# A change to a kernel

A Trainium2 kernel in raw Bass for eight cores. Each change is traced through the code before it is run; then its result is given, and at the end why.

## The inputs

From the reference program:

~~~python
D_MODEL = 1024
BATCH = 8
SEQ = 2048
DEPTH = 1
DEC_BATCH = 128
DEC_SEQ = 8
PAST_LEN = 16384
PAGE_SIZE = 128
D_CONV = D_MODEL
CONV_WIDTH = 3
POOL_WINDOWS = (2, 4, 8, 16)
N_POOL_GROUPS = len(POOL_WINDOWS)
D_POOL = D_MODEL
POOL_GROUP = D_POOL // N_POOL_GROUPS
POOL_BUF = max(POOL_WINDOWS) - 1
D_FF = 4 * D_MODEL
D_IN_ALL = 3 * D_CONV + D_POOL + 2 * D_MODEL
EPS = 1e-6
kernel_name = "gated_conv_pool_hybrid_step"
def setup_inputs(seed: int = 0) -> dict:
    key = jax.random.key(seed)
    ks = jax.random.split(key, 16)
    n = jax.random.normal
    f32 = jnp.float32
    return {
        "x_prompt": n(ks[0], (BATCH, SEQ, D_MODEL), f32),
        "x_sample": n(ks[1], (DEC_BATCH, DEC_SEQ, D_MODEL), f32),
        "state_conv": n(ks[2], (DEPTH, DEC_BATCH, CONV_WIDTH - 1, D_CONV), f32),
        "state_pool": n(ks[3], (DEPTH, DEC_BATCH, POOL_BUF, D_POOL), f32),
        "g_pre_mix": 1.0 + 0.05 * n(ks[4], (DEPTH, D_MODEL), f32),
        "w_in": n(ks[5], (DEPTH, D_MODEL, D_IN_ALL), f32) * D_MODEL ** -0.5,
        "b_gate": 0.1 * n(ks[6], (DEPTH, 2 * D_MODEL), f32),
        "w_conv": n(ks[7], (DEPTH, CONV_WIDTH, D_CONV), f32) * CONV_WIDTH ** -0.5,
        "w_out_conv": n(ks[8], (DEPTH, D_CONV, D_MODEL), f32) * D_CONV ** -0.5,
        "w_pool_group": n(ks[9], (DEPTH, N_POOL_GROUPS, POOL_GROUP, POOL_GROUP), f32) * POOL_GROUP ** -0.5,
        "pool_scale": 1.0 + 0.05 * n(ks[10], (DEPTH, D_POOL), f32),
        "w_o": n(ks[11], (DEPTH, D_MODEL, D_MODEL), f32) * D_MODEL ** -0.5,
        "g_post_mix": 1.0 + 0.05 * n(ks[12], (DEPTH, D_MODEL), f32),
        "g_pre_mlp": 1.0 + 0.05 * n(ks[13], (DEPTH, D_MODEL), f32),
        "w_up": n(ks[14], (DEPTH, D_MODEL, D_FF), f32) * D_MODEL ** -0.5,
        "w_down": n(ks[15], (DEPTH, D_FF, D_MODEL), f32) * D_FF ** -0.5,
        "g_post_mlp": 1.0 + 0.05 * n(jax.random.fold_in(key, 99), (DEPTH, D_MODEL), f32),
    }
~~~

## The kernel

This version passes the check below. Parts that the changes do not touch are left out, as marked.

~~~python
import numpy as np
from contextlib import ExitStack
import concourse.bass as bass
import concourse.mybir as mybir
from concourse.bass_utils import run_bass_kernel_spmd
F32 = mybir.dt.float32
BF16 = mybir.dt.bfloat16
ALU = mybir.AluOpType
AF = mybir.ActivationFunctionType
SZ = {F32: 4, BF16: 2}
D = 1024
KC = 8
DFF = 4096
EPS = 1e-6
NCORES = 8
POOL_W = (2, 4, 8, 16)
def _prod(xs):
    r = 1
    for x in xs:
        r *= int(x)
    return r
class _Op:
    __slots__ = ("eng", "fn", "deps", "signal", "pos", "dma", "name", "sig", "wait_val")
    def __init__(self, eng, fn, name):
        self.eng = eng
        self.fn = fn
        self.deps = set()
        self.signal = True
        self.pos = None
        self.dma = None
        self.name = name
        self.sig = None
        self.wait_val = None
class Prog:
    ENG = ("pe", "act", "dve", "pool", "sp")
    def __init__(self, nc):
        self.nc = nc
        self.engs = {"pe": nc.tensor, "act": nc.scalar, "dve": nc.vector,
                     "pool": nc.gpsimd, "sp": nc.sync}
        self.streams = {e: [] for e in self.ENG}
        self.recs = {}
        self.dma_cnt = {}
        self.out_dmas = []
# ... lines 44 to 56 left out
        def rec(base, ds):
            if not ds:
                return [(base, base + esz)]
            inner = esz + sum((c - 1) * s_ for s_, c in ds[1:])
            s0, c0 = ds[0]
            if s0 >= 2 * inner and c0 <= 32:
                out = []
                for i in range(c0):
                    out += rec(base + i * s0, ds[1:])
                return out
            return [(base, base + esz + sum((c - 1) * s_ for s_, c in ds))]
# ... lines 68 to 71 left out
    def _acc(self, op, ap, is_write):
        iv = self._iv(ap)
        if iv is None:
            return
        key, ivs, p0, p1 = iv
        if key == "PS":
            ivs = sorted({(b * 2048, b * 2048 + 2048) for lo, hi in ivs for b in range(lo // 2048, (hi - 1) // 2048 + 1)})
            p0, p1 = 0, 128
        for (lo, hi) in ivs:
            self._acc1(op, key, lo, hi, p0, p1, is_write)
    def _acc1(self, op, key, lo, hi, p0, p1, is_write):
# ... lines 83 to 99 left out
        self.recs[key] = new
    def add(self, eng, fn, reads=(), writes=(), signal=True, name="", dma=None):
        op = _Op(eng, fn, name)
        op.signal = signal
        op.dma = dma
        for ap in reads:
            if ap is not None and not isinstance(ap, (int, float)):
                self._acc(op, ap, False)
        for ap in writes:
            self._acc(op, ap, True)
        op.pos = len(self.streams[eng])
        self.streams[eng].append(op)
        return op
    def dma(self, q, out, in_, semkey, name="", is_output=False, deps=(), **kw):
        cnt = self.dma_cnt.get(semkey, 0) + 16
        self.dma_cnt[semkey] = cnt
        op = self.add(q, lambda e: e.dma_start(out=out, in_=in_, **kw), reads=[in_], writes=[out],
                      name=name, dma=(semkey, cnt))
        op.deps.update(deps)
        if is_output:
            self.out_dmas.append(op)
        return op
    def mm(self, out, lhsT, rhs, start, stop, signal=None, chain=False):
        sig = stop if signal is None else signal
        kw = dict(skip_group_check=True) if chain else {}
        return self.add("pe", lambda e: e.matmul(out, lhsT, rhs, start=start, stop=stop, **kw),
                        reads=[lhsT, rhs], writes=[out], signal=sig, name="mm")
    def tr(self, out, in_, ident, signal=True):
        return self.add("pe", lambda e: e.transpose(out, in_, ident), reads=[in_, ident], writes=[out],
                        signal=signal, name="tr")
    def act(self, out, in_, func, bias=None, scale=None, accum_out=None, name="act"):
        kw = {}
        if bias is not None:
            kw["bias"] = bias
        if scale is not None:
            kw["scale"] = scale
        if accum_out is not None:
            kw["accum_out"] = accum_out
        rd = [in_] + [x for x in (bias, scale) if x is not None and not isinstance(x, (int, float))]
        wr = [out] + ([accum_out] if accum_out is not None else [])
        return self.add("act", lambda e: e.activation(out, in_, func, **kw), reads=rd, writes=wr, name=name)
    def tt(self, eng, out, in0, in1, op, name="tt"):
        return self.add(eng, lambda e: e.tensor_tensor(out, in0, in1, op), reads=[in0, in1], writes=[out], name=name)
    def ts(self, eng, out, in0, s1, s2, op0, op1=None, name="ts"):
        rd = [in0] + [x for x in (s1, s2) if x is not None and not isinstance(x, (int, float))]
        if op1 is None:
            return self.add(eng, lambda e: e.tensor_scalar(out, in0, s1, s2, op0), reads=rd, writes=[out], name=name)
        return self.add(eng, lambda e: e.tensor_scalar(out, in0, s1, s2, op0, op1), reads=rd, writes=[out], name=name)
    def stt(self, eng, out, in0, scalar, in1, op0, op1, name="stt"):
        rd = [in0, in1] + ([scalar] if not isinstance(scalar, (int, float)) else [])
        return self.add(eng, lambda e: e.scalar_tensor_tensor(out, in0, scalar, in1, op0, op1),
                        reads=rd, writes=[out], name=name)
    def copy(self, eng, out, in_, name="copy"):
        if eng == "act":
            return self.act(out, in_, AF.Identity, name=name)
        return self.add(eng, lambda e: e.tensor_copy(out, in_), reads=[in_], writes=[out], name=name)
    def memset(self, eng, out, val, name="memset"):
        return self.add(eng, lambda e: e.memset(out, val), writes=[out], name=name)
    def emit(self, stack):
        nc = self.nc
        sems = {}
        for e in ("pe", "act", "dve", "pool"):
            sems[e] = stack.enter_context(nc.semaphore("s_" + e))
        for k in self.dma_cnt:
            sems[("dma", k)] = stack.enter_context(nc.semaphore("d_" + str(k)))
        fin = _Op("sp", None, "final")
        fin.deps = set(self.out_dmas)
# ... lines 167 to 180 left out
        for e in self.ENG:
            eng = self.engs[e]
            waited = {}
            for op in self.streams[e]:
                need = {}
                for d in op.deps:
# ... lines 187 to 189 left out
                    else:
# ... lines 191 to 194 left out
                        assert val is not None, (d.name, op.name)
                    if waited.get(key, 0) >= val:
                        continue
                    if need.get(key, 0) < val:
# ... lines 199 to 206 left out
                        ins.then_inc(sems[("dma", op.dma[0])], 16)
# ... lines 208 to 224 left out
T = 2176
NP = 2048
NT = 17
TGS = [(0, 512, "p"), (512, 512, "p"), (1024, 512, "p"), (1536, 512, "p"), (2048, 128, "s")]
HTG = [(0, 1), (2, 3, 4)]
HBASE = [0, 1024]
NSEQ = 16
O_H = 0
O_A = 34816
O_PL = O_A + 18432
O_T = O_PL + 9216
O_SPT = O_T + 24832
O_M = O_SPT + 7680
O_S = O_M + 18432
AR_BYTES = 210112
NCH = 33
O_W = 138432
LOW = 8
O_WPG = O_W + NCH * 2048
class Weights:
    def __init__(self, steps, loads):
        first, last = {}, {}
        for s, st in enumerate(steps):
            for key in st["w"]:
                first.setdefault(key, s)
                last[key] = s
        busy = [len(steps)] * LOW + [-1] * (NCH - LOW)
        self.window = {}
        self.at = {}
        for key in sorted(first, key=lambda k: first[k]):
            n, early = loads[key]["n"], loads[key].get("early", -1)
            best = None
            at = loads[key].get("at")
            for c in range(0, NCH - n + 1) if at is None else (at,):
                cand = (max(busy[c:c + n]), c)
# ... lines 260 to 263 left out
            self.window[key] = c
            self.at.setdefault(max(when + 1, early, 0), []).append((first[key], key))
            for i in range(c, c + n):
                busy[i] = last[key]
        for s in self.at:
            self.at[s].sort(key=lambda x: x[0])
def build_program():
    nc = bass.Bass("TRN2", target_bir_lowering=False)
    P = Prog(nc)
    def din(name, shape):
        return nc.dram_tensor(name, list(shape), F32, kind="ExternalInput").ap()
    def dout(name, shape):
        return nc.dram_tensor(name, list(shape), F32, kind="ExternalOutput").ap()
    x_p = din("x_p", [NP, D])
    x_s = din("x_s", [128, D])
    st_conv = din("st_conv", [128, KC, 32])
    st_pool = din("st_pool", [128, KC, 240])
    consts = din("consts", [128, 64])
    g_post_mix = din("g_post_mix", [D])
    g_pre_mlp = din("g_pre_mlp", [D])
    g_post_mlp = din("g_post_mlp", [D])
    w_a = din("w_a", [8, 128, 3, 1024])
    w_u = din("w_u", [4, 128, 2, 1024])
    w_m = din("w_m", [8, 128, 3, 1024])
    w_pg = din("w_pg", [128, 2048])
    w_o = din("w_o", [2, 128, 4096])
    w_up3 = din("w_up3", [8, 128, 3072])
    w_up1 = din("w_up1", [8, 128, 1024])
    w_dn = din("w_dn", [4, 4, 128, 2048])
    y_p = dout("y_p", [NP, D])
    y_s = dout("y_s", [128, D])
# ... lines 295 to 298 left out
    x1_d = nc.dram_tensor("x1_d", [NT, 128, D], F32, kind="Internal").ap()
    def xsrc(i):
        return x_p[i * 128:(i + 1) * 128, :] if i < 16 else x_s[:, :]
    def ydst(i):
        return y_p[i * 128:(i + 1) * 128, :] if i < 16 else y_s[:, :]
    stack = ExitStack()
    with stack:
        sb = lambda name, shape, dt: stack.enter_context(nc.sbuf_tensor(name, shape, dt))
        AR = sb("AR", [128, AR_BYTES // 2], BF16)
        IDB = sb("IDB", [128, 128], BF16)
        CS = sb("CS", [128, 72], F32)
        STT_ = sb("STAT", [128, 64], F32)
        ZO = sb("ZO", [128, KC, 2], F32)
        UO = sb("UO", [128, KC, 15], F32)
        SCT = sb("SCT", [128, KC, 32], F32)
        FAC = sb("FAC", [128, 5, 16], F32)
        PS = stack.enter_context(nc.psum_tensor("PS", [128, 8, 512], F32))
        def arv(off, dt, shape):
            return _view(AR, off, dt, shape)
        HH = [arv(O_H, BF16, [KC, 1024]), arv(O_H + 16384, BF16, [KC, 1152])]
        WPG = arv(O_WPG, BF16, [4, 2, 256])
        def hk(k, a, b):
            hf = 0 if a < 1024 else 1
            return HH[hf][:, k, a - HBASE[hf]:b - HBASE[hf]]
        def h_tile(i):
            hf = 0 if i < 8 else 1
            l = i * 128 - HBASE[hf]
            return HH[hf][:, :, l:l + 128]
# ... lines 327 to 330 left out
        def cs(col, n=1):
            return CS[:, col:col + n]
        stat_ctr = [0]
        def stat():
            i = stat_ctr[0] % 63
            stat_ctr[0] += 1
            return STT_[:, i:i + 1]
        clock = [0]
        bank_used = [0] * 8
        def touch(b):
            clock[0] += 1
            bank_used[b] = clock[0]
        def bank():
            b = min((i for i in range(8) if i not in held), key=lambda i: bank_used[i])
            touch(b)
            return b
        held = set()
        def grab():
            b = bank()
            held.add(b)
            return b
        def drop(b):
            held.discard(b)
            touch(b)
        def bank2():
            b = min(range(0, 8, 2), key=lambda i: max(bank_used[i], bank_used[i + 1]))
            touch(b)
            touch(b + 1)
            return b
        def pair(b):
            return bass.AP(PS, b * 512, [[4096, 128], [1, D]])
        ctr = {}
        def rot(key, n):
            i = ctr.get(key, 0) % n
            ctr[key] = ctr.get(key, 0) + 1
            return i
        def rstd_from(ss):
            P.act(ss, ss, AF.Sqrt, bias=cs(C_EPS), scale=1.0 / D, name="sqrt")
            P.add("dve", lambda e: e.reciprocal(ss, ss), reads=[ss], writes=[ss], name="rstd")
            return ss
        def bcast(v):
            return bass.AP(v.tensor, 0, [[0, 128], [1, D]])
        steps = []
        loads = {}
        def step(w, fn):
            steps.append({"w": w, "f": fn})
        XS = [arv(O_M + i * 4096, F32, [D]) for i in range(11)]
        Z = [arv(O_T + i * 4112, F32, [1028]) for i in range(2)]
        ZX = arv(O_SPT, F32, [1028])
        ZSX = [arv(O_T + 8224 + i * 640, F32, [16, 10]) for i in range(2)]
        XV = [arv(O_T + 9504 + i * 2048, F32, [512]) for i in range(2)]
        TCV = [arv(O_T + 13600 + i * 2048, F32, [512]) for i in range(2)]
        XN = [arv(O_T + 17696 + i * 2048, BF16, [D]) for i in range(3)]
        UC = [arv(O_T + i * 2112, F32, [527]) for i in range(3)]
        S1 = [arv(O_T + 6336 + i * 2048, F32, [512]) for i in range(2)]
        S2 = [arv(O_T + 10432 + i * 2048, F32, [512]) for i in range(2)]
        USX = [arv(O_T + 14528 + i * 1472, F32, [16, 23]) for i in range(2)]
        TMPC = arv(O_T + 17472, F32, [16])
        PB = arv(O_T + 17536, F32, [527])
        QB = arv(O_T + 19648, F32, [527])
        PSX = arv(O_T + 21760, F32, [16, 23])
        QSX = arv(O_T + 23232, F32, [16, 23])
        SPT = arv(O_SPT, F32, [KC, 240])
        o = O_S + 5376
        XR_, MT_, HN_ = [], [], []
        XR_.append([arv(o + i * 4096, F32, [D]) for i in range(3)])
        MT_.append([o + 12288, O_S])
        HN_.append([arv(o + 24576 + i * 2048, BF16, [D]) for i in range(5)])
        GPM = arv(o + 16384, F32, [D])
        GPL = arv(o + 20480, F32, [D])
        XR_.append([arv(b_, F32, [D]) for b_ in (143360, 147456, 76992, 81088, 85184, 55296)])
        MT_.append([68800, O_S])
        HN_.append([arv(b_, BF16, [D]) for b_ in (89280, 91328, 72896, 74944)])
        assert o + 24576 + 5 * 2048 <= O_W + LOW * 2048
        def chunk(key, c):
            base = O_W + (W.window[key] + c) * 2048
            return arv(base, BF16, [KC, 128])
        def block(key):
            return arv(O_W + W.window[key] * 2048, BF16, [KC, 512])
        P.dma("act", CS[:, 0:64], consts, "const")
        xload = {}
        def load_x(i, deps=()):
            xload[i] = P.dma("sp", XS[i % 11], xsrc(i), "x%d" % (i % 11), name="xload", deps=deps)
        IDF = arv(O_T + 9504, F32, [128])
        P.memset("pool", IDF, 0.0)
        P.add("pool", lambda e: e.affine_select(out=IDF, in_=IDF, compare_op=ALU.not_equal, fill=1.0, base=0,
                                                pattern=[[-1, 128]], channel_multiplier=1),
              reads=[IDF], writes=[IDF], name="ident")
        P.add("pool", lambda e: e.iota(FAC[:, 4, :], pattern=[[1, 16]], base=1, channel_multiplier=0,
                                       allow_small_or_imprecise_dtypes=True),
              writes=[FAC[:, 4, :]], name="iota")
        P.memset("dve", cs(C_EPS), EPS)
        P.act(STT_[:, 63:64], cs(C_EPS), AF.Sqrt, name="act_table_warm")
        P.copy("dve", IDB[:, :], IDF)
        def late_setup():
            for g, w in enumerate(POOL_W):
                P.ts("dve", FAC[:, g, :], FAC[:, 4, :], float(w), None, ALU.min)
                P.add("dve", lambda e, g=g: e.reciprocal(FAC[:, g, :], FAC[:, g, :]),
                      reads=[FAC[:, g, :]], writes=[FAC[:, g, :]], name="recip")
                P.ts("dve", FAC[:, g, :], FAC[:, g, :], float(w), None, ALU.mult)
                P.ts("dve", cs(C_PS + 2 * g, 2), cs(C_PS + 2 * g, 2), 1.0 / w, None, ALU.mult)
            P.dma("sp", SCT[:, :, :], st_conv, "stc", name="stload")
        def to_hT(src, i, gcol):
            b = bank()
            pb = PS[:, b, :].bitcast(BF16)
            for k in range(KC):
                P.tr(pb[:, k * 128:(k + 1) * 128], src[:, k * 128:(k + 1) * 128], IDB[:, :], signal=(k == KC - 1))
            gb = bass.AP(CS, gcol, [[72, 128], [1, KC], [0, 128]])
            P.tt("dve", h_tile(i), pb.rearrange("p (k t) -> p k t", t=128), gb, ALU.mult,
                 name="evacT")
            touch(b)
        def x_norm(i, eng="dve"):
            x = XS[i % 11]
            ss = stat()
            P.act(XN[i % 3], x, AF.Square, accum_out=ss, name="sq")
            rstd_from(ss)
            P.ts(eng, XN[i % 3], x, ss, None, ALU.mult, name="xn")
        def x_tr(i):
            to_hT(XN[i % 3], i, C_GM)
        for h in range(2):
            for j in range(8):
                if h == 0:
                    for c in range(3):
                        loads[("a", h, j, c)] = dict(n=1, early=max(0, min(j - 1, 3)) if j > 2 else 0)
                else:
                    loads[("a", h, j)] = dict(n=3)
        def a_keys(h, j):
            return [("a", h, j, c) for c in range(3)] if h == 0 else [("a", h, j)]
        def a_mm(j, tg, banks, cols=None, cset=(0, 1, 2)):
            h = 0 if tg < 2 else 1
            c0, n, kind = TGS[tg]
            lo, hi = cols or (0, n)
            for c in cset:
                wt = chunk(("a", 0, j, c), 0) if h == 0 else chunk(("a", h, j), c)
                for k in range(KC):
                    P.mm(PS[:, banks[c], lo:hi], wt[:, k, :], hk(k, c0 + lo, c0 + hi), start=(k == 0), stop=(k == KC - 1))
        def a_ew(j, tg, banks):
# ... lines 468 to 473 left out
            if kind == "p":
# ... lines 475 to 477 left out
                v = lambda ap: ap[:, 0:n]
                dst = ApT[:, j, l0:l0 + n]
                if tg == 2:
                    P.copy("act", zb[:, 0:2], ZO[:, j, :])
            else:
# ... lines 483 to 485 left out
                v = lambda ap: ap[:, 0:n].rearrange("p (s t) -> p s t", t=8)
                dst = ApT[:, j, l0:l0 + n].rearrange("p (s t) -> p s t", t=8)
                P.copy("act", zb[:, :, 0:2], SCT[:, j, :].rearrange("p (s t) -> p s t", t=2))
            P.copy("act", v(xv), v(PS[:, bxv, :]), name="xv")
            P.tt("dve", zsl(2, 2 + nn), v(PS[:, bcg, :]), v(xv), ALU.mult, name="z")
            P.act(v(tcv), zsl(0, nn), AF.Identity, scale=cs(C_WC + j), name="cv0")
            P.stt("dve", v(tcv), zsl(1, 1 + nn), cs(C_WC + 8 + j), v(tcv), ALU.mult, ALU.add, name="cv1")
# ... lines 493 to 498 left out
            elif tg in (1, 3):
                P.copy("act", ZO[:, j, :], zb[:, 1024:1026])
        def a_unit(j, tg, pre=(), post=()):
            def f():
                for fn in pre:
                    fn()
                banks = (bank(), bank(), bank())
                a_mm(j, tg, banks)
                a_ew(j, tg, banks)
                for fn in post:
                    fn()
            step(a_keys(0 if tg < 2 else 1, j), f)
        def warm(n):
            b = bank()
            wide = bass.AP(IDB, 0, [[128, 128], [0, 4], [1, 128]])
            for i in range(n):
                P.mm(PS[:, b, :].rearrange("p (a t) -> p a t", t=128), IDB[:, :], wide, start=True, stop=True,
                     signal=(i == n - 1))
        def head():
# ... lines 518 to 529 left out
            a_mm(0, 0, bk, (0, 128), (1,))
            x_tr(3)
            a_mm(0, 0, bk, (128, 256), (1,))
            a_mm(0, 0, bk, (256, 384), (1,))
# ... lines 534 to 537 left out
        def head2():
            bk = (bank(), bank(), bank())
            a_mm(1, 0, bk)
            x_norm(4, "pool")
            a_ew(1, 0, bk)
            x_norm(5, "pool")
        step(a_keys(0, 1), head2)
        def head3():
            bk = (bank(), bank(), bank())
            a_mm(2, 0, bk)
            x_tr(4)
            x_tr(5)
            x_norm(6, "pool")
            a_ew(2, 0, bk)
            x_norm(7, "pool")
        step(a_keys(0, 2), head3)
        def head4():
            bk = [(bank(), bank(), bank()) for _ in range(2)]
            for s in range(4):
                for j in range(2):
                    a_mm(j, 1, bk[j], (s * 128, s * 128 + 128))
                if s < 2:
                    x_tr(6 + s)
            for j in range(2):
                a_ew(j, 1, bk[j])
        step(a_keys(0, 0) + a_keys(0, 1), head4)
        a_unit(2, 1)
        order = [(j, tg) for j in range(3, 8) for tg in (0, 1)]
        x_at = {}
        for n_ in range(9):
            x_at[n_] = (8 + n_,)
        for n_, (j, tg) in enumerate(order):
            pre, post = [], []
            for i in x_at.get(n_, ()):
                pre.append(lambda i=i: x_norm(i))
                if i + 3 < NT:
                    pre.append(lambda i=i: load_x(i + 3))
            for i in x_at.get(n_ - 1, ()):
                post.append(lambda i=i: x_tr(i))
            if n_ == 1:
                post.append(late_setup)
            a_unit(j, tg, pre, post)
        for h in range(2):
            for g in range(4):
                loads[("u", h, g)] = dict(n=2, early=3)
            for m in range(8):
                loads[("m", h, m)] = dict(n=3, early=3)
        prev_uc = {}
        def u_unit(j, tg):
            h = 0 if tg < 2 else 1
            c0, n, kind = TGS[tg]
# ... lines 589 to 609 left out
            else:
# ... lines 611 to 614 left out
                outv = plT[:, pj, l0:l0 + n].rearrange("p (s t) -> p s t", t=8)
                P.copy("act", uc[:, :, 0:15], SPT[:, j, :].rearrange("p (s t) -> p s t", t=15))
            E = 15 + nn
            P.copy("act", sl(uc, 15, E), pu, name="u")
# ... lines 619 to 644 left out
        def m_unit(m, tg):
# ... lines 646 to 665 left out
            for b in (b1, b2, bA, bB):
                touch(b)
        def phase_b(h):
            tgs = HTG[h]
            for j in range(2):
                for tg in tgs:
                    step([("u", h, 0)], lambda j=j, tg=tg: u_unit(j, tg))
            for g in range(4):
                for mm_ in range(2):
                    m = 2 * g + mm_
                    for tg in tgs:
                        def f(m=m, tg=tg, g=g, mm_=mm_):
                            m_unit(m, tg)
                            if g < 3:
                                u_unit(2 * g + 2 + mm_, tg)
                        step([("m", h, m)] + ([("u", h, g + 1)] if g < 3 else []), f)
        for nh in range(2):
            loads[("o", nh)] = dict(n=4, at=LOW + 4 * nh)
        O_KEYS = [("o", 0), ("o", 1)]
        def s_buf(i):
            v = 0 if i < 8 else 1
            return (XR_[v][i % 3 if i < 8 else (i - 8) % 6], arv(MT_[v][i % 2], F32, [D]), arv(MT_[v][i % 2], BF16, [D]),
                    HN_[v][i % len(HN_[v])])
        def load_xr(i):
            P.dma("sp", s_buf(i)[0], xsrc(i), "xr%d" % (i % 6), name="xreload")
        s_bank = {}
        x1_store = {}
        def s_mm(i):
            l = i * 128 - HBASE[0 if i < 8 else 1]
            b2 = bank2()
            for nh in range(2):
                wo = block(("o", nh))
                for k in range(KC):
                    P.mm(PS[:, b2 + nh, :], mgT[:, k, l:l + 128], wo[:, k, :], start=(k == 0), stop=(k == KC - 1))
            s_bank[i] = b2
        def s_b1(i):
            b2 = s_bank.pop(i)
            pm = pair(b2)
            ss = stat()
            xr, mt, mtj, hn = s_buf(i)
            P.act(mtj, pm, AF.Square, accum_out=ss, name="sq_mix")
            rstd_from(ss)
            P.stt("dve", mt, pm, ss, GPM, ALU.mult, ALU.mult, name="mixn")
            touch(b2)
            touch(b2 + 1)
            P.tt("pool", xr, mt, xr, ALU.add, name="x1")
        def s_b2(i):
            x1, mt, mtj, hn = s_buf(i)
            x1_store[i] = P.dma("sp", x1_d[i, :, :], x1, "x1s%d" % (i % 6), name="x1store")
            ss = stat()
            P.act(hn, x1, AF.Square, accum_out=ss, name="sq_x1")
            rstd_from(ss)
            P.stt("dve", hn, x1, ss, GPL, ALU.mult, ALU.mult, name="hn")
            nx = i + 3 if i < 8 else i + 6
            if (i < 8 and nx < 8) or (i >= 8 and nx < NT):
                load_xr(nx)
            dst = h_tile(i)
            key = "ts%d" % (i % 6)
            cnt = P.dma_cnt[key] = P.dma_cnt.get(key, 0) + 16
            P.add("sp", lambda e: e.dma_start_transpose(out=dst, in_=hn), reads=[hn], writes=[dst], name="xpose",
                  dma=(key, cnt))
        def b0_first():
            P.dma("sp", SPT[:, :, :], st_pool, "stp", name="stload")
            P.dma("sp", GPM, bcast(g_post_mix), "gpm")
            P.dma("sp", GPL, bcast(g_pre_mlp), "gpl")
            for i in range(3):
                load_xr(i)
        n0 = len(steps)
        phase_b(0)
        f0 = steps[n0]["f"]
        steps[n0]["f"] = lambda: (b0_first(), f0())
        for j in range(8):
            for n_, tg in enumerate(HTG[1]):
                pre, post, w = [], [], a_keys(1, j)
                if n_ == 0:
                    post = [lambda j=j: s_mm(j)]
                    post += [lambda j=j: s_b1(j)]
                    w = w + O_KEYS
                elif n_ == 1:
                    post = [lambda j=j: s_b2(j)]
                a_unit(j, tg, pre, post)
                steps[-1]["w"] = w
        n1 = len(steps)
        phase_b(1)
        n_b = len(steps)
        def after(s, fn):
            f = steps[s]["f"]
            steps[s]["f"] = lambda: (f(), fn())
        def b_tail():
            b_last()
            for t in range(8, 13):
                load_xr(t)
        after(n_b - 7, b_tail)
        def b_last():
            P.dma("sp", ncp, ZO[:, :, :], "so0", is_output=True)
            P.dma("sp", npp, UO[:, :, :], "so1", is_output=True)
            P.dma("sp", ncs, SCT[:, :, :], "so2", is_output=True)
            P.dma("sp", nps, SPT[:, :, :], "so3", is_output=True)
        HT = [list(range(0, 8)), list(range(8, 16))]
        SMP = 16
        mlp_loads = {}
        def at_step(s, fn):
            mlp_loads.setdefault(s, []).append(fn)
        O_Y = 100352
        W0, W1, W2, W3 = (144576 + i * 16384 for i in range(4))
        LAY = [
            dict(ts=118784, u=[100352 + i * 2048 for i in range(9)],
                 raw=[171200 + i * 6144 for i in range(3)], a22=[189632 + i * 2048 for i in range(4)],
                 ws=[[197824 + e * 6144 + i * 2048 for i in range(3)] for e in range(2)], s1=None,
                 b=[W0, W2, W1, W3], t1=[116736 + i * 4096 for i in range(4)],
                 cr2=[133120 + i * 2048 for i in range(4)], cl2=[67584 + i * 2048 for i in range(4)]),
            dict(ts=O_Y, u=[W1 + i * 2048 for i in range(8)] + [189632],
                 raw=[W3, W3 + 6144, W0], a22=[W3 + 12288, W3 + 14336, W0 + 6144, W0 + 8192],
                 ws=[[W2 + e * 6144 + i * 2048 for i in range(3)] for e in range(2)], s1=[W0 + 10240, 191680],
# ... lines 780 to 782 left out
        GPO = arv(0, F32, [D])
        XLB = dict(enumerate((4096, 8192, 12288, 43008, 47104, 75776, 79872, 38912,
                              8192, 43008, 47104, 75776, 79872, 34816, 38912, 67584, 4096)))
        SMT = arv(12288, F32, [D])
        SA = arv(133120, BF16, [32, 128])
        JUNK = arv(141312, BF16, [D])
        hf2 = [slice(0, 512), slice(512, 1024)]
        def act_at(u, q, n=1):
            v = arv(O_A + (u // 8) * 32768 + q * 8192 + (u % 8) * 1024, BF16, [n * 512])
            return v
        def hq(half, q):
            return HH[half][:, 4 * (q // 2):4 * (q // 2) + 4, (q % 2) * 512:(q % 2) * 512 + 512]
        def ts_at(half, i):
            return arv(LAY[half]["ts"] + i * 4096, BF16, [4, 512])
        T_1, T_2, T_3, T_4 = range(4)
        def h_sums(half, which=range(4)):
            t1, t2, t3, t4 = (ts_at(half, i) for i in range(4))
            for o_, a_, b_ in [((t1, hq(half, 1), hq(half, 0)), (t2, hq(half, 3), t1),
                                (t3, hq(half, 3), hq(half, 1)), (t4, hq(half, 2), t2))[i] for i in which]:
                P.tt("dve", o_, a_, b_, ALU.subtract, name="hs")
        for n_, d_ in enumerate((6, 5, 3, 2)):
            after(n_b - d_, lambda n_=n_: h_sums(0, [n_]))
        def up_raw(half, b, i):
            L = LAY[half]
            off = L["raw"][b % 3] + i * 2048 if i < 3 else L["a22"][b % 4]
            return arv(off, BF16, [8, 128])
        def up_s(half, b, i):
            L = LAY[half]
            if i == 1:
                return up_raw(half, b, 2) if L["s1"] is None else arv(L["s1"][b % 2], BF16, [8, 128])
            return arv(L["ws"][b % 2][{2: 0, 3: 1, 4: 2}[i]], BF16, [8, 128])
        def load_up(half, b):
            L = LAY[half]
            P.dma("pool", arv(L["raw"][b % 3], BF16, [3072]), w_up3[b], "ur%d" % (b % 3), name="wload")
            P.dma("pool", arv(L["a22"][b % 4], BF16, [1024]), w_up1[b], "ua%d" % (b % 4), name="wload")
        def up_sums(half, b):
            a11, a12, a21, a22 = (up_raw(half, b, i) for i in range(4))
            s1, s2, s3, s4 = (up_s(half, b, i) for i in (1, 2, 3, 4))
            P.tt("dve", s3, a11, a21, ALU.subtract, name="ws")
            P.tt("dve", s1, a21, a22, ALU.add, name="ws")
            P.tt("dve", s2, s1, a11, ALU.subtract, name="ws")
            P.tt("dve", s4, a12, s2, ALU.subtract, name="ws")
        def up_mm(half, b, e, bk, wt, src, start):
            for k in range(4):
                P.mm(PS[:, bk, :], wt[:, 4 * e + k, :], src[:, k, :], start=(start and k == 0),
                     stop=(k == 3), chain=True)
        ub = {}
        def ubuf(half, kind, b, e):
            u = 2 * b + e
            base, n = {"p": (0, 2), "q": (2, 3), "c": (5, 2), "t": (7, 2)}[kind]
            return arv(LAY[half]["u"][base + u % n], F32, [512])
        def relu_sq(eng, dst, x):
            if eng == "act":
                P.act(x, x, AF.Relu, name="relu")
                P.act(dst, x, AF.Square, name="rsq")
            else:
                P.stt(eng, dst, x, 0.0, x, ALU.max, ALU.mult, name="rsq")
# ... lines 840 to 861 left out
        def up_fin(half, b, part):
            for e in range(2):
                u = 2 * b + e
                if part == 6:
                    relu_sq("act", act_at(u, 2), ubuf(half, "c", b, e))
                elif part == 7:
                    relu_sq("dve", act_at(u, 3), ubuf(half, "q", b, e))
                elif part == 4:
                    t = ubuf(half, "t", b, e)
                    P.tt("pool", act_at(u, 1), t, t, ALU.mult, name="sq21")
                else:
                    relu_sq("dve", act_at(u, 0), ubuf(half, "p", b, e))
# ... lines 874 to 951 left out
        def bq(half, q, u, n=1):
            return arv(LAY[half]["b"][q] + u * 1024, BF16, [n * 512])
        def y_at(u, n=1):
            return arv(O_Y + u * 1024, BF16, [n * 512])
        def load_dn(half, q, pieces=range(4)):
            for pc in pieces:
                P.dma("pool", bq(half, q, 4 * pc, 4), w_dn[q, pc], "dn%d_%d" % (q, pc), name="wload")
        def xl_at(i):
            return arv(XLB[i], F32, [D])
        def load_xl(*ts):
            for i in ts:
                P.dma("sp", xl_at(i), x1_d[i, :, :], "xl%d" % (i % 8 if i < 16 else 8), name="x1load", deps=[x1_store[i]])
        def d_mm(bk, lhs, i, rhs, us, start, stop, sig):
            for u in us:
                P.mm(PS[:, bk, :], lhs(u)[:, i * 128:(i + 1) * 128], rhs(u), start=(start and u == us[0]),
                     stop=(stop and u == us[-1]), signal=(sig and u == us[-1]), chain=True)
        A_ = [lambda u, q=q: act_at(u, q) for q in range(4)]
        def d_smp(half, bk, odd, q, pc, start, stop):
            us = range(4 * pc, 4 * pc + 4)
            for u in us:
                P.mm(PS[:, bk, :], SA[:, 2 * u + odd, :], bq(half, q, u), start=(start and u == us[0]),
                     stop=(stop and u == us[-1]), signal=(u == us[-1]))
# ... lines 974 to 986 left out
        def t1v(half, i, side=None):
            off = LAY[half]["t1"][i]
            return arv(off, F32, [D]) if side is None else arv(off + side * 2048, F32, [512])
        def a_sum(out_q, in0, in1, op):
            for g in range(2):
                P.tt("dve", out_q(8 * g, 8), in0(8 * g, 8), in1(8 * g, 8), op, name="as")
        def aq(q):
            return lambda u, n: act_at(u, q, n)
        def b_sum(half, out, in0, in1, op, pieces=range(4)):
            for pc in pieces:
                P.tt("dve", bq(half, out, 4 * pc, 4), bq(half, in0, 4 * pc, 4), bq(half, in1, 4 * pc, 4), op, name="bs")
        def out_tile(half, i, x, xl, ydst_):
            ss = stat()
            P.act(JUNK, x, AF.Square, accum_out=ss, name="sq_mlp")
            rstd_from(ss)
            P.stt("dve", x, x, ss, GPO, ALU.mult, ALU.mult, name="mlpn")
            P.tt("pool", x, x, xl, ALU.add, name="y")
            P.dma("sp", ydst_, x, "y%d" % (i % 4), name="ystore", is_output=True)
        def d0(half):
            a_sum(lambda u, n: y_at(u, n), aq(2), aq(3), ALU.add)
            a_sum(aq(2), aq(0), aq(2), ALU.subtract)
            if half == 0:
                P.dma("sp", GPO, bcast(g_post_mlp), "gpo")
            load_xl(*((0, 1, 2) if half == 0 else (SMP, 8)))
# ... lines 1011 to 1030 left out
        def cr2v(half, i):
            return arv(LAY[half]["cr2"][i], F32, [512])
        def cl2v(half, i):
            return arv(LAY[half]["cl2"][i], F32, [512])
# ... lines 1035 to 1079 left out
        def d4(half):
            load_xl(*((3, 4, 5, 6) if half == 0 else (9, 10, 11, 12)))
            for pc in range(4):
                us = range(4 * pc, 4 * pc + 4)
                for i in range(4):
                    d_mm(dn["b"][i], A_[0], i, lambda u: bq(half, 0, u), us, False, pc == 3, pc == 3)
            for i in range(4):
                x = t1v(half, i, 1)
                P.tt("dve", x, PS[:, dn["b"][i], :], x, ALU.add, name="C12")
            if half == 0:
                h_sums(1)
# ... lines 1091 to 1123 left out
        for n_, i in enumerate(tiles2):
            def fn(n_=n_, i=i):
                if n_ == 0:
                    load_xr(13)
                s_mm(i)
                s_b1(i)
                if n_ > 1:
                    s_b2(i - 2)
                if n_ == 6:
                    up_sums(0, 0)
# ... lines 1134 to 1136 left out
        for half in range(2):
            for p in range(9):
                def fn(half=half, p=p):
                    if p == 8:
                        up_step(half, p, [lambda pc=pc: d_p1(half, pc) for pc in range(4)],
                                [lambda: None, lambda: load_dn(1, 1, (0, 1, 2))] if half == 1 else ())
                    elif half == 0 and p == 0:
                        up_step(half, p, mid=[lambda: s_b2(NT - 2), lambda: s_b2(NT - 1)])
                    else:
                        up_step(half, p)
# ... lines 1147 to 1159 left out
                else:
                    if p == 4:
                        at_step(s_, lambda: load_dn(1, 0))
                    if p == 8:
                        at_step(s_, lambda: load_dn(1, 2))
            for n_, df in enumerate((d0, d1, d2, d3, d4, d5, d6)):
                def fn(df=df, half=half):
                    df(half)
                s_ = len(steps)
                step([], fn)
                if n_ == 0:
                    if half == 0:
                        at_step(s_, lambda: load_dn(0, 3))
                    else:
                        at_step(s_, lambda: (load_dn(1, 1, (3,)), load_dn(1, 3)))
                if n_ == 4 and half == 0:
                    at_step(s_, lambda: load_up(1, 0))
                    at_step(s_, lambda: load_up(1, 1))
        W = Weights(steps, loads)
        srcs = {}
# ... lines 1180 to 1190 left out
        wl = {}
        def issue(key, deps=()):
            n, c = loads[key]["n"], W.window[key]
            src = srcs[key]
            dst = arv(O_W + c * 2048, BF16, [n, 1024]) if len(src.shape) == 3 else arv(O_W + c * 2048, BF16, [n * 1024])
            wl[key] = P.dma("pool", dst, src, "w%d_%d" % (c, n), name="wload", deps=deps)
        for i in range(4):
            load_x(i)
        pending = []
        def flush(n):
            for key in pending[:n]:
                issue(key)
                if key == ("a", 0, 2, 2):
                    for i in range(4, 8):
                        load_x(i, [wl[("a", 0, 1, 1)]] if i == 4 else ())
            del pending[:n]
        for s, st in enumerate(steps):
            for _, key in W.at.get(s, ()):
                if key in [("a", 0, 1, 2), ("a", 0, 2, 0), ("a", 0, 2, 1), ("a", 0, 2, 2)]:
                    pending.append(key)
                    continue
                deps = ()
                if key == ("a", 0, 0, 0):
                    deps = [xload[0]]
                elif key == ("a", 0, 3, 0):
                    deps = [xload[5]]
                issue(key, deps)
                if key == ("a", 0, 3, 2):
                    for i in range(8, 11):
                        load_x(i, [wl[("a", 0, 3, 0)]] if i == 8 else ())
                if key == ("a", 0, 7, 2):
                    P.dma("pool", WPG[:, :, :, :], w_pg, "wpg")
            for fn in mlp_loads.get(s, ()):
                fn()
            st["f"]()
        nwait = P.emit(stack)
    return nc
_NC_CACHE = {}
def kernel(**inputs):
    f = lambda a: np.ascontiguousarray(np.asarray(a, dtype=np.float32))
    x_prompt = f(inputs["x_prompt"])
    x_sample = f(inputs["x_sample"])
    state_conv = f(inputs["state_conv"])[0]
    state_pool = f(inputs["state_pool"])[0]
    col = lambda v: f(v).reshape(-1, 128).T
    w_in = f(inputs["w_in"]).reshape(KC, 128, 6, 8, 128)
    cols = lambda s: w_in[:, :, s].transpose(2, 1, 0, 3)
    xv_, b_, c_, u_, gc_, gp_ = (cols(s) for s in range(6))
    oc_ = f(inputs["w_out_conv"]).reshape(KC, 128, 8, 128).transpose(2, 1, 0, 3)
    wide = lambda w, n: f(w).reshape(-1, KC, 128, n, 512)
    up_ = f(inputs["w_up"]).reshape(2, 4, 128, 8, 2, 2, 128).transpose(3, 2, 5, 0, 4, 1, 6).reshape(8, 128, 4, 1024)
    shared = {
        "consts": f(np.concatenate([col(inputs["b_gate"]), f(inputs["w_conv"]).reshape(3, 8, 128).transpose(2, 0, 1).reshape(128, 24),
                                    col(inputs["pool_scale"]), col(inputs["g_pre_mix"]), col(inputs["g_pre_mlp"])], axis=1)),
        "g_post_mix": f(inputs["g_post_mix"]).reshape(D),
        "g_pre_mlp": f(inputs["g_pre_mlp"]).reshape(D),
        "g_post_mlp": f(inputs["g_post_mlp"]).reshape(D),
        "w_a": f(np.stack([xv_, c_, b_], axis=2)).reshape(8, 128, 3, 1024),
        "w_u": f(u_.reshape(4, 2, 128, KC, 128).transpose(0, 2, 1, 3, 4)).reshape(4, 128, 2, 1024),
        "w_m": f(np.stack([oc_, gc_, gp_], axis=2)).reshape(8, 128, 3, 1024),
        "w_pg": f(f(inputs["w_pool_group"]).reshape(4, 2, 128, 256).transpose(2, 0, 1, 3)).reshape(128, 2048),
        "w_o": f(wide(inputs["w_o"], 2).transpose(0, 3, 2, 1, 4)).reshape(2, 128, 4096),
        "w_up3": f(up_[:, :, :3]).reshape(8, 128, 3072),
        "w_up1": f(up_[:, :, 3]).reshape(8, 128, 1024),
        "w_dn": f(f(inputs["w_down"]).reshape(4, 4, 2, 128, 2, 512).transpose(2, 4, 0, 3, 1, 5)).reshape(4, 4, 128, 2048),
    }
    in_maps = []
    for c in range(NCORES):
        m = dict(shared)
        m["x_p"] = x_prompt[c]
        m["x_s"] = x_sample[16 * c:16 * (c + 1)].reshape(128, D)
        m["st_conv"] = f(state_conv[16 * c:16 * (c + 1)].reshape(32, KC, 128).transpose(2, 1, 0))
        m["st_pool"] = f(state_pool[16 * c:16 * (c + 1)].reshape(240, KC, 128).transpose(2, 1, 0))
        in_maps.append(m)
    if "nc" not in _NC_CACHE:
        _NC_CACHE["nc"] = build_program()
    nc = _NC_CACHE["nc"]
    res = run_bass_kernel_spmd(nc, in_maps, core_ids=list(range(NCORES)))
    R = res.results
    back = lambda a, n: np.asarray(a).reshape(128, KC, n).transpose(2, 1, 0).reshape(n, D)
    y_prompt = np.stack([R[c]["y_p"] for c in range(NCORES)], axis=0)
    y_sample = np.concatenate([R[c]["y_s"].reshape(16, 8, D) for c in range(NCORES)], axis=0)
    ncp = np.stack([back(R[c]["ncp"], 2) for c in range(NCORES)], axis=0)[None]
    npp = np.stack([back(R[c]["npp"], 15) for c in range(NCORES)], axis=0)[None]
    ncs = np.concatenate([back(R[c]["ncs"], 32).reshape(16, 2, D) for c in range(NCORES)], axis=0)[None]
    nps = np.concatenate([back(R[c]["nps"], 240).reshape(16, 15, D) for c in range(NCORES)], axis=0)[None]
    return tuple(np.ascontiguousarray(a, dtype=np.float32) for a in (y_prompt, y_sample, ncp, npp, ncs, nps))
~~~

## The check

Each version is built for the chip and then run in the instruction-level simulator with its race detector on. The run must end, and the outputs must be finite and agree with the reference within bounds. A version can fail by a data race, a semaphore race, a deadlock, NaN or inf, wrong values, a read of memory that it has not written, or a refusal by the build. The simulator fills memory that was never written with NaN and refuses most reads of bytes that still belong to an earlier tile. The race detector takes semaphore waits and drains, with what follows from them, as order. Queue order serves between TensorE's matmuls and transposes, except in the row-tile case below; on another engine it does not order a compute instruction's write after an earlier compute instruction's read, whatever the distance. It also counts as data races, when nothing orders them, two engines on one PSUM bank and 32-partition quadrant, reads included; two matmuls from different row tiles of one tiling mode into one bank and quadrant; and two Pool instructions in which different Q7 cores both read or both write the same 16 partitions, the cores being counted from each operand's start partition. A wait on an engine's compute instruction covers its earlier compute instructions. Most reads of SBUF or PSUM bytes last written under another tensor's name are refused, padding included.

## Change 1, to the kernel above

~~~diff
--- before.py
+++ after.py
@@ -279,6 +279,7 @@
     st_conv = din("st_conv", [128, KC, 32])
     st_pool = din("st_pool", [128, KC, 240])
     consts = din("consts", [128, 64])
+    g_pre_mix = din("g_pre_mix", [D])
     g_post_mix = din("g_post_mix", [D])
     g_pre_mlp = din("g_pre_mlp", [D])
     g_post_mlp = din("g_post_mlp", [D])
@@ -374,7 +375,11 @@
         loads = {}
         def step(w, fn):
             steps.append({"w": w, "f": fn})
-        XS = [arv(O_M + i * 4096, F32, [D]) for i in range(11)]
+        XSB = [O_M + i * 4096 for i in range(11)] + [O_M + i * 4096 for i in (5, 6, 7)] + \
+              [O_M + i * 4096 for i in (11, 12, 13)]
+        XS = [arv(b_, F32, [D]) for b_ in XSB]
+        XSN = [arv(b_, BF16, [D]) for b_ in XSB]
+        GM = arv(O_PL, F32, [D])
         Z = [arv(O_T + i * 4112, F32, [1028]) for i in range(2)]
         ZX = arv(O_SPT, F32, [1028])
         ZSX = [arv(O_T + 8224 + i * 640, F32, [16, 10]) for i in range(2)]
@@ -410,7 +415,7 @@
         P.dma("act", CS[:, 0:64], consts, "const")
         xload = {}
         def load_x(i, deps=()):
-            xload[i] = P.dma("sp", XS[i % 11], xsrc(i), "x%d" % (i % 11), name="xload", deps=deps)
+            xload[i] = P.dma("sp", XS[i], xsrc(i), "x%d" % (i % 11), name="xload", deps=deps)
         IDF = arv(O_T + 9504, F32, [128])
         P.memset("pool", IDF, 0.0)
         P.add("pool", lambda e: e.affine_select(out=IDF, in_=IDF, compare_op=ALU.not_equal, fill=1.0, base=0,
@@ -440,11 +445,19 @@
                  name="evacT")
             touch(b)
         def x_norm(i, eng="dve"):
-            x = XS[i % 11]
+            x = XS[i]
             ss = stat()
             P.act(XN[i % 3], x, AF.Square, accum_out=ss, name="sq")
             rstd_from(ss)
-            P.ts(eng, XN[i % 3], x, ss, None, ALU.mult, name="xn")
+            if i < 8:
+                P.ts(eng, XN[i % 3], x, ss, None, ALU.mult, name="xn")
+            else:
+                P.stt("dve", XSN[i], x, ss, GM, ALU.mult, ALU.mult, name="xn")
+        def xpose(src, i, key):
+            cnt = P.dma_cnt[key] = P.dma_cnt.get(key, 0) + 16
+            dst = h_tile(i)
+            P.add("sp", lambda e: e.dma_start_transpose(out=dst, in_=src), reads=[src], writes=[dst], name="xpose",
+                  dma=(key, cnt))
         def x_tr(i):
             to_hT(XN[i % 3], i, C_GM)
         for h in range(2):
@@ -572,8 +585,6 @@
                 pre.append(lambda i=i: x_norm(i))
                 if i + 3 < NT:
                     pre.append(lambda i=i: load_x(i + 3))
-            for i in x_at.get(n_ - 1, ()):
-                post.append(lambda i=i: x_tr(i))
             if n_ == 1:
                 post.append(late_setup)
             a_unit(j, tg, pre, post)
@@ -719,21 +730,22 @@
             nx = i + 3 if i < 8 else i + 6
             if (i < 8 and nx < 8) or (i >= 8 and nx < NT):
                 load_xr(nx)
-            dst = h_tile(i)
-            key = "ts%d" % (i % 6)
-            cnt = P.dma_cnt[key] = P.dma_cnt.get(key, 0) + 16
-            P.add("sp", lambda e: e.dma_start_transpose(out=dst, in_=hn), reads=[hn], writes=[dst], name="xpose",
-                  dma=(key, cnt))
-        def b0_first():
-            P.dma("sp", SPT[:, :, :], st_pool, "stp", name="stload")
+            xpose(hn, i, "ts%d" % (i % 6))
+        def after(s_, fn):
+            f = steps[s_]["f"]
+            steps[s_]["f"] = lambda: (f(), fn())
+        n0 = len(steps)
+        phase_b(0)
+        def b0_vectors():
             P.dma("sp", GPM, bcast(g_post_mix), "gpm")
             P.dma("sp", GPL, bcast(g_pre_mlp), "gpl")
             for i in range(3):
                 load_xr(i)
-        n0 = len(steps)
-        phase_b(0)
         f0 = steps[n0]["f"]
-        steps[n0]["f"] = lambda: (b0_first(), f0())
+        steps[n0]["f"] = lambda: (P.dma("sp", SPT[:, :, :], st_pool, "stp", name="stload"), f0())
+        for i in range(8, NT):
+            after(n0 + i - 7, lambda i=i: xpose(XSN[i], i, "tx%d" % (i % 6)))
+        after(n0 + 12, b0_vectors)
         for j in range(8):
             for n_, tg in enumerate(HTG[1]):
                 pre, post, w = [], [], a_keys(1, j)
@@ -748,9 +760,6 @@
         n1 = len(steps)
         phase_b(1)
         n_b = len(steps)
-        def after(s, fn):
-            f = steps[s]["f"]
-            steps[s]["f"] = lambda: (f(), fn())
         def b_tail():
             b_last()
             for t in range(8, 13):
@@ -1203,6 +1212,7 @@
                 if key == ("a", 0, 2, 2):
                     for i in range(4, 8):
                         load_x(i, [wl[("a", 0, 1, 1)]] if i == 4 else ())
+                    P.dma("sp", GM, bcast(g_pre_mix), "gm")
             del pending[:n]
         for s, st in enumerate(steps):
             for _, key in W.at.get(s, ()):
@@ -1242,6 +1252,7 @@
     shared = {
         "consts": f(np.concatenate([col(inputs["b_gate"]), f(inputs["w_conv"]).reshape(3, 8, 128).transpose(2, 0, 1).reshape(128, 24),
                                     col(inputs["pool_scale"]), col(inputs["g_pre_mix"]), col(inputs["g_pre_mlp"])], axis=1)),
+        "g_pre_mix": f(inputs["g_pre_mix"]).reshape(D),
         "g_post_mix": f(inputs["g_post_mix"]).reshape(D),
         "g_pre_mlp": f(inputs["g_pre_mlp"]).reshape(D),
         "g_post_mlp": f(inputs["g_post_mlp"]).reshape(D),
~~~

### Trace

1. Hunks in diff order.
- `g_pre_mix` becomes a [1024] DRAM input.
- `XSB` gives each of 17 tiles an address. `XSN` is the BF16 view, and `GM` sits at `O_PL`.
- `load_x` writes `XS[i]`, with the semaphore key still `i % 11`.
- `x_norm` for i >= 8 writes `XSN[i]` with `stt` and `GM`. `xpose` is a helper on SP.
- `x_tr` for tiles 8 to 16 is removed from the A units.
- `s_b2` uses the helper with keys `ts%d`. `after` moves up.
- `b0_first` is split. SPT loads at step n0. Transposes of tiles 8..16 follow steps n0+1..n0+9 with keys `"tx%d" % (i % 6)`. `b0_vectors` follows n0+12.
- `GM` is loaded once in `flush`, and the host passes `g_pre_mix`.

2. Addresses. `O_PL`=53248, `O_T`=62464, `O_SPT`=87296, `O_M`=94976, `O_S`=113408, `O_W`=138432. Tiles 8, 9, 10 are at 127744, 131840, 135936. Tiles 11, 12, 13 are at 115456, 119552, 123648. Tiles 14, 15, 16 are at 140032, 144128, 148224, ending at 152320. Do weights reach there? `busy = [len(steps)] * LOW` keeps the first eight chunks out, and `at=LOW + 4 * nh` starts at 154816. The slots are clear of weights.

3. `GM` covers 53248..57344. Is it written before x_norm(8)? It is issued when `("a", 0, 2, 2)` is flushed, beside the loads of tiles 4..7 that head2 and head3 need, so it precedes the unit n_=0 that reads it. `ApT` ends at 53248. The pool result region is written only from n0, after x_norm(16) at n_=8, and `add` records that read. This holds.

4. Operands. `stt` on VectorE takes SBUF F32 inputs, a [128,1] scalar and BF16 output. In-place narrowing writes byte 2k while reading byte 4k. Both inputs are SBUF and start at partition 0. The transpose source is 2-byte, 128 partitions, and each base is a multiple of 32. The destination is SBUF, issued from SP, the same form as the `hn` transpose. All transposes stay on the SP stream, so the two-stream corruption described in the Trainium skill's "DMA: Bandwidth & Descriptors" does not arise.

5. Load semaphores x0..x5 now serve different slots. Tile 11 uses x0, earlier used by tile 0. Its slot 5 was read by sq(5) on ScalarE, later in that stream than sq(0), which waited for x0; xn(5) follows too. Tiles 12 and 13 behave alike. Tile 14 uses x3 and writes fresh slot 11, so it has no buffer dependency. Is the tile 3 increment finished, and its waits passed? The preceding SP instruction, load 13, must wait for readers of tile 7 in slot 7. xn(7) on Pool follows rstd(7) on VectorE, behind the tile 3 work, and sq(7) follows sq(3). The SP sequencer reaches load 14 only after that wait. Tiles 15 and 16 (x4, x5) follow the same chain. No fault here.

6. Do the half-1 destinations have current readers? `h_tile(8..16)` lies in `HH[1]`, while phase_b(0) works on tiles 0..7. First readers are `a_mm(0, 2)` units after phase_b(0), and all nine transposes are added earlier. Data production in program order is right.

7. Do phase_b(0) writes hit the kept sources? The merge region spans 94976..113408 and `SPT` 87296..94976, both clear. Scratch of `m_unit` is in left-out lines. Tile 11 at 115456..117504 lies between `O_S` and `O_S + 5376` and is transposed only after the step n0+4 that runs the first `m_unit`. The deciding lines are not printed, so this stays open and carries no verdict.

8. Transpose semaphores. Keys for i = 8..16: tx2, tx3, tx4, tx5, tx0, tx1, tx2, tx3, tx4. So tiles 8 and 14 share tx2 (values 16, 32), 9 and 15 share tx3, 10 and 16 share tx4. Is the first transpose of a pair complete before the second is issued?
- Transpose 14 reads `XSN[14]`, written by VectorE in phase A, and writes `h_tile(14)`. Neither touches tile 8's source or destination.
- Between n0+1 and n0+7 the printed SP stream holds only transposes 9..13, each with its own source and destination. None waits for tx2.
- Buffers 127744..129792 (tile 8 source) are first rewritten by `load_xr(2)` in `b0_vectors`, after n0+12. No printed line reuses them earlier.

Thus both transposes can be in flight together. SP queue order does not help: the Trainium skill's DMA page says completion is not FIFO per issuing engine, and that two DMAs in flight sharing one semaphore let a wait pass before the first has landed.

9. Is there a wait at the lower value? `GPM` at 135168..139264 overwrites tile 10's source at 135936..137984, so the DMA after n0+12 needs tile 10's count, tx4 >= 16. Tile 16 was issued after n0+9 with the same tx4. Its 16 increments, or a mix of both DMAs', can meet that wait. On PE, `a_mm(0, 2)` reads tiles 8..11 and needs tx2, tx3 and tx4 at 16 likewise. `GPL` at 139264..143360 overlaps tile 14's source at 140032..142080 and needs tx2 >= 32, but that SP wait comes after the tx4 >= 16 wait and leaves it untouched. Parts of `emit` are left out, yet `dma=(key, cnt)` fixes the counts at 16 and 32.

10. Did the older `ts%d` keys have the same gap? Tiles 0 and 6 share ts0, but `HN_[0]` has five buffers. hn(5) rewrites tile 0's source and so waits for transpose 0, before hn(6) and transpose 6. Source reuse ordered that pair. The new sources are all distinct, so that ordering is gone.

11. Other places. `b0_vectors` comes late, but `GPM` and `GPL` are first read in `s_b1` and `s_b2`, after phase_b(0). Seven new semaphore names are a small growth. No wait cycle appears: the transposes depend only on phase A results.

12. Weighing. The shared tx semaphores give a wait that increments of two unordered transposes can meet, on every schedule, since nothing printed separates the issues. The step 7 overlap is only possible and would show as wrong values at the end. The forecast is a semaphore race on tx4, or on tx2 or tx3.

Verdict before the run: it fails with a semaphore race (chance of passing: 10 in 100).

### Result

The version failed with a semaphore race.

~~~text
SemaphoreRace: SP (I-10196) waits for semaphore $155 d_tx4 >= 16, which can be met by SP (I-10176) (incremented it to 16) and also by SP (I-10194) (incremented it to 32): on hardware the wait may pass after either.
~~~

## Trying a fix

Steps 8 and 9 found it. $155 is `tx4`: I-10176 is tile 10's transpose (16), I-10194 is tile 16's (32), and I-10196 is the `GPM` load of `b0_vectors`, over tile 10's source. The second issue needs the first's count; a dependency per key supplies it without more semaphores.

~~~diff
--- before.py
+++ after.py
@@ -454,9 +454,12 @@
             else:
                 P.stt("dve", XSN[i], x, ss, GM, ALU.mult, ALU.mult, name="xn")
+        last_x = {}
         def xpose(src, i, key):
             cnt = P.dma_cnt[key] = P.dma_cnt.get(key, 0) + 16
             dst = h_tile(i)
-            P.add("sp", lambda e: e.dma_start_transpose(out=dst, in_=src), reads=[src], writes=[dst], name="xpose",
-                  dma=(key, cnt))
+            op = P.add("sp", lambda e: e.dma_start_transpose(out=dst, in_=src), reads=[src], writes=[dst], name="xpose",
+                       dma=(key, cnt))
+            op.deps.update(last_x.get(key, ()))
+            last_x[key] = [op]
         def x_tr(i):
             to_hT(XN[i % 3], i, C_GM)
~~~

Transposes 14, 15 and 16 are now issued only after tx2, tx3 and tx4 reach 16, so their increments follow those that a wait for 16 counted. The `ts` keys get the same order. No semaphore or byte is added, and each wait points to an earlier DMA, so no cycle arises. The main risk is the open point of step 7: scratch of the first `m_unit` over tile 11's source would now show as wrong values. Chance of passing: 76 in 100.

The patched version passed the check.

The pass confirms the order now kept within each tx key, and the patch cures the fault; it was not run on a chip. It gives up overlap between transposes 8 and 14, 9 and 15, 10 and 16. The added order on the `ts` keys was not tested alone; by step 10 source reuse already orders tiles 0 and 6. "is the `GPM` load" rests partly on left-out lines and is only likely. Values stayed right despite the open point of step 7.

## Why change 1 failed

Completion increments of two DMAs on one semaphore may mix unless the later DMA is issued after the earlier count is complete; SP queue order does not supply that. This comes from the Trainium skill's DMA page. Before the change, tiles 8 to 16 went through TensorE and the `x_tr` evacuation, so these tx semaphores did not exist. Of the `ts` transposes, step 10 shows that reuse of an `hn` buffer orders tiles 0 and 6; it does not trace the other pairs.

A chip could be harmed (not run). The same page says that engines finish independently and that increments of a later DMA can fill the count of an earlier one. `GPM` could then overwrite tile 10's source while it is still being read.

The trace in hindsight. The forecast before the first run was right, and steps 8 and 9 decided it. They hold.

Steps 3 and 7 place the `ApT`, pool and merge regions by offset names, since the view definitions are left out. Steps 6, 8 and 9 also rest on the unseen bodies of `u_unit` and `m_unit`, and partly on `emit`. The patched version keeps the addresses of step 7 and passed, so the possible overlap there did no damage that the check could see; that settles nothing about the chip.

To carry over. When DMAs that share a semaphore by a modulo key are moved to distinct buffers, check every wait for the earlier count. The later DMA must still be ordered after the completion of the earlier one, or after that wait. Buffer reuse may have been the only thing that gave this order, as with `hn(5)` between transposes 0 and 6.
